# Loading the memory tokens in per-pair column slices, and moving the gate matmuls and their consumers one unit later

A Trainium2 kernel in raw Bass, reviewed for correctness before it was run.

## The reference

~~~python
import jax, jax.numpy as jnp
from jax import lax
import numpy as np
D_MODEL = 2048
BATCH = 1
SEQ = 256
DEPTH = 1
N_MEM = 256
WIDTH_A = D_MODEL
WIDTH_B = D_MODEL
MIX_WIDTH = WIDTH_A + WIDTH_B
HEAD_DIM = 128
N_HEADS_B = WIDTH_B // HEAD_DIM
CONV_WIDTH_A = 3
CONV_WIDTH_B = 4
LRU_C = 8.0
XATTN_HEADS = 4
XATTN_HEAD_DIM = D_MODEL // XATTN_HEADS
IN_COLS = 4 * WIDTH_A + 2 * WIDTH_B
RMS_EPS = 1e-6
kernel_name = "hymba_shortconv_rglru_memxattn"
def rms_norm(x, g):
    xf = x.astype(jnp.float32)
    y = xf * lax.rsqrt(jnp.mean(xf * xf, axis=-1, keepdims=True) + RMS_EPS)
    return (y * g.astype(jnp.float32)).astype(x.dtype)
def causal_depthwise_conv(u, w, b):
    k_width = w.shape[0]
    s = u.shape[1]
    up = jnp.pad(u, ((0, 0), (k_width - 1, 0), (0, 0)))
    y = b
    for k in range(k_width):
        y = y + up[:, k:k + s] * w[k]
    return y
def _lin_rec_combine(c1, c2):
    a1, b1 = c1
    a2, b2 = c2
    return a1 * a2, a2 * b1 + b2
def rg_lru(xc, w_r, b_r, w_i, b_i, lam):
    bsz, s, _ = xc.shape
    xh = xc.reshape(bsz, s, N_HEADS_B, HEAD_DIM)
    r_pre = jnp.einsum('bshi,hij->bshj', xh, w_r).reshape(bsz, s, WIDTH_B) + b_r
    i_pre = jnp.einsum('bshi,hij->bshj', xh, w_i).reshape(bsz, s, WIDTH_B) + b_i
    r = jax.nn.sigmoid(r_pre.astype(jnp.float32))
    i = jax.nn.sigmoid(i_pre.astype(jnp.float32))
    log_a = -LRU_C * r * jax.nn.softplus(-lam.astype(jnp.float32))
    a = jnp.exp(log_a)
    mult = jnp.sqrt(-jnp.expm1(2.0 * log_a))
    mult = mult.at[:, 0].set(1.0)
    u = mult * i * xc.astype(jnp.float32)
    _, h = lax.associative_scan(_lin_rec_combine, (a, u), axis=1)
    return h.astype(xc.dtype)
def memory_cross_attention(hn, mn, w_q, w_kv, w_o):
    bsz, s, _ = hn.shape
    m = mn.shape[1]
    q = (hn @ w_q).reshape(bsz, s, XATTN_HEADS, XATTN_HEAD_DIM)
    kv = mn @ w_kv
    k = kv[..., :D_MODEL].reshape(bsz, m, XATTN_HEADS, XATTN_HEAD_DIM)
    v = kv[..., D_MODEL:].reshape(bsz, m, XATTN_HEADS, XATTN_HEAD_DIM)
    scores = jnp.einsum('bshd,bmhd->bhsm', q, k).astype(jnp.float32) * (XATTN_HEAD_DIM ** -0.5)
    p = jax.nn.softmax(scores, axis=-1).astype(v.dtype)
    o = jnp.einsum('bhsm,bmhd->bshd', p, v).reshape(bsz, s, D_MODEL)
    return o @ w_o
def setup_inputs(seed: int = 0) -> dict:
    key = jax.random.key(seed)
    ks = jax.random.split(key, 24)
    f32 = jnp.float32
    nrm = lambda k, shape, scale: jax.random.normal(k, shape, f32) * scale
    a_base = jax.random.uniform(ks[10], (DEPTH, WIDTH_B), f32, 0.9, 0.999)
    return {
        "x": nrm(ks[0], (BATCH, SEQ, D_MODEL), 1.0),
        "mem": nrm(ks[1], (BATCH, N_MEM, D_MODEL), 1.0),
        "norm_mix_g": 1.0 + nrm(ks[2], (DEPTH, D_MODEL), 0.02),
        "w_in": nrm(ks[3], (DEPTH, D_MODEL, IN_COLS), D_MODEL ** -0.5),
        "conv_a_w": nrm(ks[4], (DEPTH, CONV_WIDTH_A, WIDTH_A), CONV_WIDTH_A ** -0.5),
        "conv_a_b": nrm(ks[5], (DEPTH, WIDTH_A), 0.01),
        "conv_b_w": nrm(ks[6], (DEPTH, CONV_WIDTH_B, WIDTH_B), CONV_WIDTH_B ** -0.5),
        "conv_b_b": nrm(ks[7], (DEPTH, WIDTH_B), 0.01),
        "w_rgate": nrm(ks[8], (DEPTH, N_HEADS_B, HEAD_DIM, HEAD_DIM), HEAD_DIM ** -0.5),
        "b_rgate": nrm(ks[9], (DEPTH, WIDTH_B), 0.01),
        "w_igate": nrm(ks[11], (DEPTH, N_HEADS_B, HEAD_DIM, HEAD_DIM), HEAD_DIM ** -0.5),
        "b_igate": nrm(ks[12], (DEPTH, WIDTH_B), 0.01),
        "lru_lambda": jnp.log(a_base) - jnp.log1p(-a_base),
        "w_out": nrm(ks[13], (DEPTH, MIX_WIDTH, D_MODEL), MIX_WIDTH ** -0.5),
        "norm_x_g": 1.0 + nrm(ks[14], (DEPTH, D_MODEL), 0.02),
        "norm_mem_g": 1.0 + nrm(ks[15], (DEPTH, D_MODEL), 0.02),
        "w_q": nrm(ks[16], (DEPTH, D_MODEL, D_MODEL), D_MODEL ** -0.5),
        "w_kv": nrm(ks[17], (DEPTH, D_MODEL, 2 * D_MODEL), D_MODEL ** -0.5),
        "w_o": nrm(ks[18], (DEPTH, D_MODEL, D_MODEL), D_MODEL ** -0.5),
        "norm_f_g": 1.0 + nrm(ks[19], (D_MODEL,), 0.02),
    }
def reference(x, mem, norm_mix_g, w_in, conv_a_w, conv_a_b, conv_b_w, conv_b_b,
              w_rgate, b_rgate, w_igate, b_igate, lru_lambda, w_out,
              norm_x_g, norm_mem_g, w_q, w_kv, w_o, norm_f_g):
    h = x
    for l in range(DEPTH):
        hn = rms_norm(h, norm_mix_g[l])
        proj = hn @ w_in[l]
        v_a, b_a, c_a, g_a, x_b, g_b = jnp.split(
            proj, np.cumsum([WIDTH_A] * 4 + [WIDTH_B])[:].tolist(), axis=-1)
        y_a = b_a * causal_depthwise_conv(c_a * v_a, conv_a_w[l], conv_a_b[l])
        y_a = y_a * jax.nn.silu(g_a)
        x_c = causal_depthwise_conv(x_b, conv_b_w[l], conv_b_b[l])
        y_b = rg_lru(x_c, w_rgate[l], b_rgate[l], w_igate[l], b_igate[l], lru_lambda[l])
        y_b = y_b * jax.nn.silu(g_b)
        h = h + jnp.concatenate([y_a, y_b], axis=-1) @ w_out[l]
        h = h + memory_cross_attention(rms_norm(h, norm_x_g[l]), rms_norm(mem, norm_mem_g[l]),
                                       w_q[l], w_kv[l], w_o[l])
    return rms_norm(h, norm_f_g)
_drawn_inputs = setup_inputs
def setup_inputs(seed=0):
    import zlib
    import numpy as np
    out = dict(_drawn_inputs(seed))
    spreads = {}
    factors = {'norm_mix_g': 3.364,
     'conv_a_b': 43.589,
     'conv_b_b': 57.664,
     'b_rgate': 64.0,
     'b_igate': 64.0,
     'norm_x_g': 28.575,
     'norm_mem_g': 27.149,
     'norm_f_g': 8.526}
    for name, (base, spread) in spreads.items():
        noise = np.random.default_rng([zlib.crc32(name.encode()), seed]).standard_normal(out[name].shape)
        drawn = base * np.exp(spread * noise) if base else spread * noise
        out[name] = __import__('jax').numpy.asarray(drawn.astype(out[name].dtype))
    for name, factor in factors.items():
        out[name] = (out[name] * factor).astype(out[name].dtype)
    return out
~~~

## The kernel before

This version passed the check below.

Parts that the change does not touch are left out, as marked.

~~~python
from contextlib import ExitStack
import numpy as np
import concourse.bass as bass
from concourse import mybir
from concourse.alu_op_type import AluOpType as ALU
F32 = mybir.dt.float32
F32R = mybir.dt.float32r
ACT = mybir.ActivationFunctionType
AX_X = mybir.AxisListType.X
P = 128
EPS = 1e-6
LRU_C = 8.0
HEADS = 4
def hybrid_layer(nc, x, mem, norm_mix_g, w_in, conv_a_w, conv_a_b, conv_b_w, conv_b_b,
                 w_rgate, b_rgate, w_igate, b_igate, lru_lambda, w_out,
                 norm_x_g, norm_mem_g, w_q, w_kv, w_o, norm_f_g, out):
    S, D = x.shape[1], x.shape[2]
    M = mem.shape[1]
    assert x.shape[0] == 1 and M == S and S == 2 * P
    TT = S // P
    KD = D // P
    KM = w_out.shape[1] // P
    UW = 1024
    PW = 256
    PK = UW // PW
    PU = KD // PK
    MW = 512
    MK = UW // MW
    MT = PW // P
    RING = 4
    HD = D // HEADS
    HC = HD // P
    SCORE_SCALE = float(HD) ** -0.5
    PAIRS = D // PW
    NG = D // MW
    KINDS = (4, 5, 0, 2, 1, 3)
    U_PAIR = len(KINDS) * PU
    U_OUT = PAIRS * U_PAIR
    U_GO = KM // MK
    U_K0 = U_OUT + NG * U_GO
    U_KH = (HD // PW) * PU
    U_V = KD // MK
    U_HEAD = U_KH + U_V + U_KH
    U_ATT = U_K0 + U_KH
    U_LAST = U_ATT + (HEADS - 1) * U_HEAD
    U_WO = U_LAST + U_KH + U_V
    U_END = U_WO + NG * U_V
    assert all(u % RING == 0 for u in (U_PAIR, U_OUT, U_GO, U_K0, U_KH, U_V, U_ATT, U_LAST, U_WO))
    xs = x[0].rearrange("(t p) d -> p t d", p=P)
    ms = mem[0].rearrange("(t p) d -> p t d", p=P)
    outs = out[0].rearrange("(t p) d -> p t d", p=P)
    rows = lambda w: w[0].rearrange("(k p) n -> p k n", p=P)
    win_r, wout_r, wq_r, wkv_r, wo_r = (rows(w) for w in (w_in, w_out, w_q, w_kv, w_o))
    with ExitStack() as ctx:
        def sb(name, shape, dt=F32, stack=ctx):
            return stack.enter_context(nc.sbuf_tensor(name, shape, dt))
        def sem(name):
            return ctx.enter_context(nc.semaphore(name))
# ... lines 59 to 69 left out
        TURNS_BEFORE = (range(0, 8), range(8, 12), range(12, 16), ())
        WEIGH_LAST = 2
        UNITS_AMID = (3, 7, 11, 15)
        SOFTPLUS_AMID = 7
        H_TURNS = (range(0, 2), range(2, 4), range(4, 6), range(6, 8), range(8, 11), range(11, 14), range(14, 16), ())
# ... lines 75 to 77 left out
        VN = {n: KD * k for k, n in enumerate(
            ["mix_g", "x_g", "mem_g", "aw0", "aw1", "aw2", "ab", "bw0", "bw1", "bw2", "bw3", "bb", "br", "bi", "lam"])}
        VN["decay"] = VN["lam"] + KD
        def v_(name, m):
            return vflat[:, VN[name] + m:VN[name] + m + 1] if isinstance(m, int) else vflat[:, bass.ds(m + VN[name], 1)]
        x_ss, x_ms = small[:, 50:54].rearrange("p (t n) -> p t n", t=2), small[:, 0:2]
        x_rt, x_rs = small[:, 2:4], small[:, 4:6]
# ... lines 85 to 91 left out
        acc = ctx.enter_context(nc.psum_tensor("acc", [P, 2, 2, 512], F32))
        aux = ctx.enter_context(nc.psum_tensor("aux", [P, 4, 512], F32))
# ... lines 94 to 96 left out
        hi_ready = sem("hi_ready")
        units_used = sem("units_used")
        acc_freed = sem("acc_freed")
        table_early = sem("table_early")
# ... lines 101 to 120 left out
        ga_silu, ya_ready, ya_hi, ya_lo = sem("ga_silu"), sem("ya_ready"), sem("ya_hi"), sem("ya_lo")
        mem_landed, mem_squared, mem_stat, mem_staged = (sem("mem_landed"), sem("mem_squared"), sem("mem_stat"),
                                                         sem("mem_staged"))
        h_squared, h_stat = sem("h_squared"), sem("h_stat")
# ... lines 125 to 131 left out
        with ExitStack() as with_mem:
            memb = sb("memb", [P, TT, D], stack=with_mem)
            with ExitStack() as first:
                xn = sb("xn", [P, TT, D], stack=first)
# ... lines 136 to 175 left out
        def _(sp_):
# ... lines 177 to 189 left out
            def unit(i, per, c, w, k0, nk, base, col, width):
# ... lines 191 to 196 left out
                dst = raw[:, c % RING, :].rearrange("p (k n) -> p k n", k=nk)
                src = w[:, k0:k0 + nk, bass.ds(first_column, width)]
                sp_.dma_start(dst, src).then_inc(raw_landed[c % RING], 16)
            with sp_.Fori(0, PAIRS) as i:
                for g, kind in enumerate(KINDS):
                    for q in range(PU):
                        unit(i, U_PAIR, g * PU + q, win_r, q * PK, PK, i * PW, kind * D, PW)
            with sp_.Fori(0, NG // 2) as i:
                for s in range(2):
                    for q in range(U_GO):
                        unit(i, 2 * U_GO, U_OUT + s * U_GO + q, wout_r, q * MK, MK, i * (2 * MW), s * MW, MW)
            def keys(i, per, u, base, col, w):
                for g in range(HD // PW):
                    for q in range(PU):
                        unit(i, per, u + g * PU + q, w, q * PK, PK, base, col + g * PW, PW)
            def values(i, per, u, base, col, w):
                for q in range(U_V):
# ... lines 214 to 223 left out
            for t in range(TT):
                for c in range(NG):
                    sp_.wait_ge((out_dve, out_act)[c % 2], t * (NG // 2) + c // 2 + 1)
                    cols = slice(c * MW, (c + 1) * MW)
                    sp_.dma_start(outs[:, t, cols], h[:, t, cols]).then_inc(stored, 16)
            sp_.wait_ge(stored, 16 * TT * NG)
        @block.gpsimd
        def _(pool):
            pool.memset(ident[:], 0.0).then_inc(ident_zero, 1)
            pool.wait_ge(ident_zero, 1)
            pool.affine_select(out=ident[:], in_=ident[:], compare_op=ALU.not_equal, fill=1.0, base=0,
                               pattern=[[-1, P]], channel_multiplier=1).then_inc(ident_ready, 1)
            def chain(ins):
                steps[0] += 1
                ins.then_inc(softplus_pool, 1)
                pool.wait_ge(softplus_pool, steps[0])
            def gate_weights(head):
                heads = slice(head, head + MT) if isinstance(head, int) else bass.ds(head, MT)
                for k, w in enumerate((w_rgate, w_igate)):
                    pool.dma_start(gw[:, k], w[0, heads].rearrange("m i j -> i m j")).then_inc(gate_w_landed, 16)
            pool.wait_ge(x_stat, 8)
            for c in range(D // 2, D, MW):
                nc.gpsimd.tensor_scalar(xn[:, 1, c:c + MW], h[:, 1, c:c + MW], x_rs[:, 1:2], None,
                                        ALU.mult).then_inc(x_scaled_pool, 1)
            gate_weights(0)
            z, den, inv, r, r2, poly, neg = (sp[:, k, :] for k in range(1, 8))
            lam = vflat[:, VN["lam"]:VN["lam"] + KD]
            steps = [0]
            pool.wait_ge(softplus_act, 2)
            chain(nc.gpsimd.tensor_scalar(den, z, 1.0, 2.0, ALU.mult, ALU.add))
            pool.wait_ge(softplus_dve, 1)
            chain(nc.gpsimd.tensor_tensor(r, z, inv, ALU.mult))
            chain(nc.gpsimd.tensor_tensor(r2, r, r, ALU.mult))
            chain(nc.gpsimd.tensor_scalar(poly, r2, 1.0 / 19, 1.0 / 17, ALU.mult, ALU.add))
            for k in range(15, 0, -2):
                chain(nc.gpsimd.tensor_tensor(poly, poly, r2, ALU.mult))
                chain(nc.gpsimd.tensor_scalar(poly, poly, 1.0, 1.0 / k, ALU.mult, ALU.add))
            chain(nc.gpsimd.tensor_tensor(poly, poly, r, ALU.mult))
            chain(nc.gpsimd.tensor_scalar(neg, lam, -1.0, 0.0, ALU.mult, ALU.max))
            chain(nc.gpsimd.tensor_scalar(neg, neg, LRU_C / 2, 0.0, ALU.mult, ALU.add))
            chain(nc.gpsimd.tensor_scalar(poly, poly, LRU_C, 0.0, ALU.mult, ALU.add))
            nc.gpsimd.tensor_tensor(vflat[:, VN["decay"]:VN["decay"] + KD], poly, neg, ALU.add).then_inc(decay_ready, 1)
            pool.wait_ge(units_used, PU)
            pool.dma_start(memb[:], ms).then_inc(mem_landed, 16)
            with pool.Fori(1, PAIRS) as i:
                pool.wait_ge(gates_done, i)
                gate_weights(i * MT)
            pool.wait_ge(turn_lo, 3 * KD)
            pool.dma_start(fg[:], norm_f_g.rearrange("(o d) -> o d", o=1).to_broadcast([P, D])).then_inc(fg_landed, 16)
        @block.tensor
        def _(pe):
            def project_unit(i, per, c, src, a, q):
                s = c % RING
                pe.wait_ge(raw_freed, i * per + c + 1 + RING)
                for kk in range(PK):
                    kc = q * PK + kk
                    for m in range(MT):
                        wh = w_hi[:, s, kk * PW + m * P:kk * PW + (m + 1) * P]
                        wl = w_lo[:, s, kk * PW + m * P:kk * PW + (m + 1) * P]
                        both = (acc[:, a, m, :], wh, src[:, kc].rearrange("p a b -> p (a b)"))
                        high = (acc[:, a, m, 0:S], wl, src[:, kc, 0, :])
                        last = kc == KD - 1
                        for o, l, r in ((high, both) if last else (both, high)):
                            mm = nc.tensor.matmul(o, l, r, start=kc == 0 and l is wh, stop=last and l is wh)
                mm.then_inc(units_used, 1)
            def mix_unit(i, per, c, src, a, q, nk, tiles=range(TT)):
                s = c % RING
                pe.wait_ge(raw_freed, i * per + c + 1 + RING)
                for kk in range(MK):
                    kc = q * MK + kk
                    wh, wl = (w[:, s, kk * MW:(kk + 1) * MW] for w in (w_hi, w_lo))
                    for t in tiles:
                        o = acc[:, a, t, :]
                        hi, lo = (src[:, kc, k, t * P:(t + 1) * P] for k in range(2))
                        nc.tensor.matmul(o, hi, wh, start=kc == 0, stop=False)
                        nc.tensor.matmul(o, hi, wl, start=False, stop=False)
                        mm = nc.tensor.matmul(o, lo, wh, start=False, stop=kc == nk - 1)
                if TT - 1 in tiles:
                    mm.then_inc(units_used, 1)
                return mm
            def turn(src, c):
                for t in range(TT):
                    mm = nc.tensor.transpose(aux[:, c % 4, t * P:(t + 1) * P], src[:, t, c * P:(c + 1) * P], ident[:])
                mm.then_inc(turn_done, 1)
            pe.wait_ge(ident_ready, 1)
            pe.wait_ge(vrows_landed, 16 * 11)
            for k in range(2):
                rows_k = P if k == 0 else (15 * KD - P)
                mm = nc.tensor.transpose(aux[:, 0, k * P:k * P + rows_k], vrows[0:rows_k, k, :], ident[0:rows_k, 0:rows_k])
            mm.then_inc(vec_turned, 1)
            def pair(i, first):
                for g in range(len(KINDS)):
                    pe.wait_ge(acc_freed, i * len(KINDS) + g + 1)
                    for q in range(PU):
                        c = g * PU + q
                        if first and c == 0:
                            pe.wait_ge(vec_ready, 1)
                        for k in (TURNS_BEFORE[c] if first and c < PU else ()):
                            if k % 4 == 0:
                                pe.wait_ge(x_scaled[0], k // 4 + 1)
                                if k < KD // 2:
                                    pe.wait_ge(x_scaled[1], k // 4 + 1)
                                else:
                                    pe.wait_ge(x_scaled_pool, (k - KD // 2) // 4 + 1)
                            if k >= 4:
                                pe.wait_ge(turn_lo, k - 3)
                            turn(xn, k)
                        if first and c < PU:
                            pe.wait_ge(turn_lo, (c + 1) * PK)
                        project_unit(i, U_PAIR, c, xT, g % 2, q)
                        if c == 7:
                            pe.wait_ge(gw_lo_ready, i + 1)
                            pe.wait_ge(xc_lo_ready, i + 1)
                            for k in range(2):
                                for m in range(MT):
                                    o = aux[:, k, m * S:(m + 1) * S]
                                    nc.tensor.matmul(o, gw_hi[:, k, m, :], xc_hi[:, m, :], start=True, stop=False)
                                    nc.tensor.matmul(o, gw_hi[:, k, m, :], xc_lo[:, m, :], start=False, stop=False)
                                    mm = nc.tensor.matmul(o, gw_lo[:, k, m, :], xc_hi[:, m, :], start=False, stop=True)
                            mm.then_inc(gates_done, 1)
            pair(0, True)
            with pe.Fori(1, PAIRS) as i:
                pair(i, False)
            G0 = PAIRS * len(KINDS)
            with pe.Fori(0, NG // 2) as i:
                for s in range(2):
                    pe.wait_ge(acc_freed, i * 2 + G0 + s + 1)
                    for q in range(U_GO):
                        if s == 0 and q == KD // MK - 1:
                            pe.wait_ge(ya_lo, PAIRS)
                        if s == 0 and q == U_GO - 1:
                            pe.wait_ge(yb_lo, PAIRS)
                        mix_unit(i, 2 * U_GO, U_OUT + s * U_GO + q, yT, s, q, KM)
                        if 4 <= q < 8:
                            if q == 4:
                                pe.wait_ge(mem_staged, i * 4 + 2 * s + 2)
                            pe.wait_ge(turn_lo, i * 8 + KD + 4 * s + (q - 4) - 3)
                            for t in range(TT):
                                mm = nc.tensor.transpose(aux[:, q - 4, t * P:(t + 1) * P],
                                                         stage[:, t, (q - 4) * P:(q - 3) * P], ident[:])
                            mm.then_inc(turn_done, 1)
            G0 += NG
            pe.wait_ge(turn_lo, 2 * KD)
            for g in range(2):
                pe.wait_ge(acc_freed, G0 + g + 1)
                for q in range(PU):
                    project_unit(0, 0, U_K0 + g * PU + q, xT, g, q)
                    for c in H_TURNS[g * PU + q]:
                        if c % 4 == 0:
                            pe.wait_ge(acc_freed, G0 - NG + c // 4 + 3)
# ... lines 374 to 445 left out
        def _(act):
            def high(i, per, c):
                s = c % RING
                act.wait_ge(raw_landed[s], i * (per // RING * 16) + (c // RING + 1) * 16)
                if c >= RING:
                    act.wait_ge(units_used, i * per + c + 1 - RING)
                nc.scalar.activation(w_hi[:, s, :], raw[:, s, :], ACT.Copy).then_inc(hi_ready, 1)
            act.wait_ge(raw_freed, RING)
            nc.scalar.activation(start[:, 2:3], start[:, 0:1], ACT.Sqrt).then_inc(table_early, 1)
            for t in range(TT):
                act.wait_ge(x_landed[t][0], 16)
                nc.scalar.activation(junk[:, t], h[:, t, 0:D // 2], ACT.Square,
                                     accum_out=x_ss[:, t, 0:1]).then_inc(x_stat, 1)
            act.wait_ge(x_stat, 6)
            nc.scalar.activation(x_rt, x_ms, ACT.Sqrt).then_inc(x_stat, 1)
            act.wait_ge(x_stat, 8)
            for c in range(0, D // 2, MW):
                nc.scalar.activation(xn[:, 1, c:c + MW], h[:, 1, c:c + MW], ACT.Copy,
                                     scale=x_rs[:, 1:2]).then_inc(x_scaled[1], 1)
            act.wait_ge(vec_ready, 1)
            def turned_high(dst, gain, count, bank):
                act.wait_ge(turn_done, count)
                nc.scalar.activation(dst, aux[:, bank, 0:S], ACT.Copy, scale=gain).then_inc(turn_hi, 1)
            def softplus_exp():
                lam = vflat[:, VN["lam"]:VN["lam"] + KD]
                nc.scalar.activation(sp[:, 0, :], lam, ACT.Abs).then_inc(softplus_act, 1)
                act.wait_ge(softplus_act, 1)
                nc.scalar.activation(sp[:, 1, :], sp[:, 0, :], ACT.Exp, scale=-1.0).then_inc(softplus_act, 1)
            for c in range(KD):
                turned_high(xT[:, c, 0, :], v_("mix_g", c), c + 1, c % 4)
                if c in UNITS_AMID:
                    high(0, 0, UNITS_AMID.index(c))
                if c == SOFTPLUS_AMID:
                    softplus_exp()
            def copy_half(dst, a, freed):
                act.wait_ge(acc_freed, freed)
                nc.scalar.activation(dst[:], acc[:, a, :, S:2 * S], ACT.Copy).then_inc(half_ready, 1)
            with act.Fori(0, PAIRS) as i:
                for c in range(U_PAIR):
                    high(i, U_PAIR, c + RING)
                    g = c // PU
                    if c % PU == PU - 1:
                        copy_half(half, g % 2, i * len(KINDS) + 2 + g)
                    if c == 4:
                        act.wait_ge(gate_w_landed, i * 32 + 32)
                        nc.scalar.activation(gw_hi[:], gw[:], ACT.Copy).then_inc(gw_hi_ready, 1)
                    if c == 5:
                        act.wait_ge(conv_b_step, i * 8 + 8)
                        nc.scalar.activation(xc_hi[:], xc[:], ACT.Copy).then_inc(xc_hi_ready, 1)
                    if c == 8:
                        act.wait_ge(gates_done, i + 1)
                        for m in range(MT):
                            nc.scalar.activation(t2[:, m, :], aux[:, 0, m * S:(m + 1) * S], ACT.Sigmoid,
                                                 bias=v_("br", i * MT + m)).then_inc(gate_sig, 1)
                            nc.scalar.activation(ig[:, m, :], aux[:, 1, m * S:(m + 1) * S], ACT.Sigmoid,
                                                 bias=v_("bi", i * MT + m)).then_inc(gate_sig, 1)
                        act.wait_ge(gate_sig, i * 4 + 4)
                        act.wait_ge(decay_ready, 1)
                        for m in range(MT):
                            nc.scalar.activation(t2[:, m, :], t2[:, m, :], ACT.Tanh,
                                                 scale=v_("decay", i * MT + m)).then_inc(tanh_ready, 1)
                    if c == 9:
                        act.wait_ge(acc_freed, i * len(KINDS) + 4)
                        nc.scalar.activation(g_sig[:], g_pre[:], ACT.Sigmoid).then_inc(gb_sig, 1)
                    if c == 12:
                        act.wait_ge(q_ready, i + 1)
                        nc.scalar.activation(qq[:], qq[:], ACT.Sqrt, scale=-4.0).then_inc(mult_ready, 1)
                    if c in (16, 20):
                        t = (c - 16) // 4
                        if c == 16:
                            act.wait_ge(mem_landed, 16)
                        nc.scalar.activation(aux[:, 2 + t, 0:PW], memb[:, t, bass.ds(i * PW, PW)], ACT.Square,
                                             accum_out=m_ss[:, t, bass.ds(i, 1)]).then_inc(mem_squared, 1)
                        act.wait_ge(mem_squared, i * TT + t + 1)
                    if c == 15:
                        act.wait_ge(yb_ready, i + 1)
                        nc.scalar.activation(yT[:, bass.ds(i * MT + KD, MT), 0, :], qq[:], ACT.Copy).then_inc(yb_hi, 1)
                    if c == 23:
                        act.wait_ge(acc_freed, i * len(KINDS) + 8)
                        nc.scalar.activation(g_sig[:], g_pre[:], ACT.Sigmoid).then_inc(ga_sig, 1)
                        act.wait_ge(ya_ready, i + 1)
                        nc.scalar.activation(yT[:, bass.ds(i * MT, MT), 0, :], va[:], ACT.Copy).then_inc(ya_hi, 1)
            HALVES = PAIRS * len(KINDS)
            act.wait_ge(mem_stat, 2)
            nc.scalar.activation(m_rt, m_rs, ACT.Sqrt).then_inc(mem_stat, 1)
            with act.Fori(0, NG // 2) as i:
                for s in range(2):
                    for q in range(U_GO):
                        c = U_OUT + s * U_GO + q
                        high(i, 2 * U_GO, c + RING)
                        if 5 <= q < 9:
                            k = q - 5
                            turned_high(xT[:, bass.ds(i * 8 + 4 * s + k, 1), 0, :].rearrange("p a b -> p (a b)"),
                                        v_("mem_g", i * 8 + 4 * s + k), i * 8 + KD + 4 * s + k + 1, k)
                        if q == U_GO - 1:
                            act.wait_ge(acc_freed, i * 2 + HALVES + s + 3)
                            for t in range(TT):
                                nc.scalar.activation(junk_a[:], h[:, t, bass.ds(i * (2 * MW) + s * MW, MW)], ACT.Square,
                                                     accum_out=h_ss[:, t, bass.ds(i * 2 + s, 1)]).then_inc(h_squared, 1)
                                act.wait_ge(h_squared, i * 4 + 2 * s + t + 1)
            def split_half(a, freed, dst, halves, unit=None):
                if not isinstance(halves, int) or halves > 0:
                    act.wait_ge(kq_lo, halves)
                copy_half(half_k, a, freed)
                if unit is not None:
                    high(*unit)
                act.wait_ge(acc_freed, freed + 1)
                nc.scalar.activation(dst, half_k[:], ACT.Copy).then_inc(kq_hi, 1)
            for c in range(U_KH):
                for k in H_TURNS[c]:
# ... lines 556 to 581 left out
            def heads_out(head):
                act.wait_ge(pv_done, head + 1)
                for b in range(2):
                    o = oT[:, bass.ds(head * HC + 2 * b, 2), 0, :] if not isinstance(head, int) else \
                        oT[:, head * HC + 2 * b:head * HC + 2 * b + 2, 0, :]
                    nc.scalar.activation(o, aux[:, 2 + b, :].rearrange("p (a b) -> p a b", a=2), ACT.Copy).then_inc(o_hi, 1)
            G0 = HALVES + NG + 2
            with act.Fori(0, HEADS - 1) as i:
                queries_values(i, U_HEAD, U_ATT, i * 5 + G0, i)
                for c in range(U_KH):
                    unit = (i, U_HEAD, U_ATT + U_KH + U_V + c + RING)
                    if c in (PU - 1, 2 * PU - 1):
                        g = c // PU
                        act.wait_ge(units_used, i * U_HEAD + U_ATT + U_KH + U_V + c + 1)
                        split_half(1 - g, i * 5 + G0 + 3 + 2 + g, k_hi[:, 2 * g:2 * g + 2, :], i * 4 + 4 + g, unit)
                    else:
# ... lines 598 to 618 left out
            for t in range(TT):
# ... lines 620 to 626 left out
                for c in range(1, NG, 2):
                    cols = slice(c * MW, (c + 1) * MW)
                    nc.scalar.activation(h[:, t, cols], memb[:, t, cols], ACT.Copy, scale=f_rs[:, t:t + 1]).then_inc(out_act, 1)
        @block.vector
        def _(dve):
# ... lines 632 to 661 left out
                if c == SOFTPLUS_AMID + 4:
                    dve.wait_ge(softplus_pool, 1)
                    v.reciprocal(sp[:, 3, :], sp[:, 2, :]).then_inc(softplus_dve, 1)
            v.memset(xb[:, :, 0:3], 0.0).then_inc(pads_zero, 1)
            v.memset(cv[:, :, 0:2], 0.0).then_inc(pads_zero, 1)
            dve.wait_ge(pads_zero, 2)
            def add_half(dst, a, halves, half_tile, ready=None):
                dve.wait_ge(half_ready, halves)
                v.tensor_tensor(dst, acc[:, a, :, 0:S], half_tile[:], ALU.add).then_inc(acc_freed, 1)
            NK = len(KINDS)
            with dve.Fori(0, PAIRS) as i:
                def freed(g):
                    dve.wait_ge(acc_freed, i * NK + g + 3)
                for c in range(U_PAIR):
                    low(i, U_PAIR, c + RING)
                    if c == 3:
                        add_half(xb[:, :, 3:S + 3], 0, i * NK + 1, half)
                        freed(0)
                    if c in (3, 4):
                        for k in range(2 * (c - 3), 2 * (c - 3) + 2):
                            for m in range(MT):
                                if k == 0:
                                    v.tensor_scalar(xc[:, m, :], xb[:, m, 0:S], v_("bw0", i * MT + m),
                                                    v_("bb", i * MT + m), ALU.mult, ALU.add).then_inc(conv_b_step, 1)
                                else:
                                    dve.wait_ge(conv_b_step, i * 8 + MT * (k - 1) + m + 1)
                                    v.scalar_tensor_tensor(out=xc[:, m, :], in0=xb[:, m, k:k + S],
                                                           scalar=v_(f"bw{k}", i * MT + m), in1=xc[:, m, :],
                                                           op0=ALU.mult, op1=ALU.add).then_inc(conv_b_step, 1)
                    if c == 5:
                        dve.wait_ge(gw_hi_ready, i + 1)
                        v.tensor_tensor(gw_lo[:], gw[:], gw_hi[:].bitcast(F32), ALU.subtract).then_inc(gw_lo_ready, 1)
                    if c == 6:
                        dve.wait_ge(decay_ready, 1)
                        dve.wait_ge(xc_hi_ready, i + 1)
                        v.tensor_tensor(xc_lo[:], xc[:], xc_hi[:].bitcast(F32), ALU.subtract).then_inc(xc_lo_ready, 1)
                    if c == 7:
                        dve.wait_ge(half_ready, i * NK + 2)
                        v.tensor_tensor(g_pre[:], acc[:, 1, :, 0:S], half[:], ALU.add).then_inc(acc_freed, 1)
                    if c == 9:
                        dve.wait_ge(tanh_ready, i * 2 + 2)
                        v.tensor_scalar(dd[:], t2[:], 1.0, None, ALU.add).then_inc(d1_ready, 1)
                        dve.wait_ge(d1_ready, i + 1)
                        v.reciprocal(dd[:], dd[:]).then_inc(d_ready, 1)
                    if c == 11:
                        dve.wait_ge(d_ready, i + 1)
                        v.tensor_tensor(ss[:], t2[:], dd[:], ALU.mult).then_inc(s_ready, 1)
                        dve.wait_ge(s_ready, i + 1)
                        v.scalar_tensor_tensor(out=qq[:], in0=ss[:], scalar=1.0, in1=ss[:], op0=ALU.subtract,
                                               op1=ALU.mult).then_inc(q_ready, 1)
                        v.tensor_scalar(aa[:], ss[:], -2.0, 1.0, ALU.mult, ALU.add).then_inc(a_ready, 1)
                        v.tensor_tensor(ig[:], ig[:], xc[:], ALU.mult).then_inc(ixc_ready, 1)
                    if c == 11:
                        add_half(va[:], 0, i * NK + 3, half)
                    if c == 13:
                        dve.wait_ge(mult_ready, i + 1)
                        v.memset(qq[:, :, 0:1], 1.0).then_inc(mult_first, 1)
                        dve.wait_ge(mult_first, i + 1)
                        dve.wait_ge(ixc_ready, i + 1)
                        v.tensor_tensor(ig[:], ig[:], qq[:], ALU.mult).then_inc(u_ready, 1)
                        dve.wait_ge(u_ready, i + 1)
                        dve.wait_ge(a_ready, i + 1)
                        for m in range(MT):
                            v.tensor_tensor_scan(dd[:, m, :], aa[:, m, :], ig[:, m, :], 0.0, ALU.mult,
                                                 ALU.add).then_inc(scanned, 1)
                    if c == 14:
                        dve.wait_ge(gb_sig, i + 1)
                        v.tensor_tensor(g_pre[:], g_pre[:], g_sig[:], ALU.mult).then_inc(gb_silu, 1)
                        dve.wait_ge(gb_silu, i + 1)
                        dve.wait_ge(scanned, i * 2 + 2)
                        v.tensor_tensor(qq[:], dd[:], g_pre[:], ALU.mult).then_inc(yb_ready, 1)
                    if c == 15:
                        ky = bass.ds(i * MT + KD, MT)
                        dve.wait_ge(yb_hi, i + 1)
                        v.tensor_tensor(yT[:, ky, 1, :], qq[:], yT[:, ky, 0, :].bitcast(F32), ALU.subtract).then_inc(yb_lo, 1)
                    if c == 15:
                        add_half(ca[:], 1, i * NK + 4, half)
                        freed(3)
                        v.tensor_tensor(cv[:, :, 2:S + 2], ca[:], va[:], ALU.mult).then_inc(cv_ready, 1)
# ... lines 741 to 758 left out
                    if c == 23:
# ... lines 760 to 766 left out
                        v.tensor_tensor(va[:], va[:], g_sig[:], ALU.mult).then_inc(ya_ready, 1)
                        ky = bass.ds(i * MT, MT)
                        dve.wait_ge(ya_hi, i + 1)
                        v.tensor_tensor(yT[:, ky, 1, :], va[:], yT[:, ky, 0, :].bitcast(F32), ALU.subtract).then_inc(ya_lo, 1)
# ... lines 771 to 778 left out
            with dve.Fori(0, NG // 2) as i:
                for s in range(2):
                    cols = bass.ds(i * (2 * MW) + s * MW, MW)
                    for q in range(U_GO):
                        c = U_OUT + s * U_GO + q
                        low(i, 2 * U_GO, c + RING)
                        if q == 2:
                            dve.wait_ge(turn_done, i * 8 + KD + 4 * s)
                            for t in range(TT):
                                v.tensor_scalar(stage[:, t, :], memb[:, t, cols], m_rs[:, t:t + 1], None,
                                                ALU.mult).then_inc(mem_staged, 1)
                        if 5 <= q < 9:
                            k = q - 5
                            kc = bass.ds(i * 8 + 4 * s + k, 1)
                            turned_low(xT[:, kc, 1, :].rearrange("p a b -> p (a b)"),
                                       xT[:, kc, 0, :].rearrange("p a b -> p (a b)"),
                                       v_("mem_g", i * 8 + 4 * s + k), i * 8 + KD + 4 * s + k + 1, k)
                        if q == U_GO - 1:
                            dve.wait_ge(units_used, i * (2 * U_GO) + c + 1)
                            v.tensor_tensor(h[:, :, cols], acc[:, s], h[:, :, cols], ALU.add).then_inc(acc_freed, 1)
            G0 += NG
            def stat(total, parts, mean, count_sem, first, wait):
# ... lines 801 to 855 left out
            def heads_out(head):
                for b in range(2):
                    kc = slice(head * HC + 2 * b, head * HC + 2 * b + 2) if isinstance(head, int) else bass.ds(head * HC + 2 * b, 2)
                    dve.wait_ge(o_hi, head * 2 + b + 1)
                    v.tensor_tensor(oT[:, kc, 1, :], aux[:, 2 + b, :].rearrange("p (a b) -> p a b", a=2),
# ... lines 861 to 875 left out
            for n in range(NG):
                for q in range(U_V):
# ... lines 878 to 882 left out
                    if q == U_V - 1 and n < NG - 1:
                        dve.wait_ge(units_used, u + 1)
                        cols = slice(n * MW, (n + 1) * MW)
                        v.tensor_tensor(h[:, :, cols], acc[:, (n + 1) % 2], h[:, :, cols], ALU.add).then_inc(acc_freed, 1)
                        if n == 0:
                            dve.wait_ge(fg_landed, 16)
                        dve.wait_ge(acc_freed, G0 + 3 + n + 3)
                        for t in range(TT):
                            v.tensor_tensor(memb[:, t, cols], h[:, t, cols], fg[:, cols], ALU.mult).then_inc(gained, 1)
            n = NG - 1
            cols = slice(n * MW, D)
            for t in range(TT):
                if t == 0:
                    dve.wait_ge(first_tile, 1)
                else:
                    dve.wait_ge(units_used, U_END)
                v.tensor_tensor(h[:, t, cols], acc[:, (n + 1) % 2, t], h[:, t, cols], ALU.add).then_inc(h_last, 1)
                dve.wait_ge(h_last, t + 1)
                v.tensor_tensor(memb[:, t, cols], h[:, t, cols], fg[:, cols], ALU.mult).then_inc(gained, 1)
                dve.wait_ge(o_squared, n * TT + t + 1)
                v.tensor_reduce(f_s1[:, t:t + 1], f_ss[:, t], AX_X, ALU.add).then_inc(f_stat, 1)
# ... lines 904 to 909 left out
                for c in range(0, NG, 2):
                    oc = slice(c * MW, (c + 1) * MW)
                    v.tensor_scalar(h[:, t, oc], memb[:, t, oc], f_rs[:, t:t + 1], None, ALU.mult).then_inc(out_dve, 1)
_INS = ['x', 'mem', 'norm_mix_g', 'w_in', 'conv_a_w', 'conv_a_b', 'conv_b_w', 'conv_b_b', 'w_rgate', 'b_rgate',
        'w_igate', 'b_igate', 'lru_lambda', 'w_out', 'norm_x_g', 'norm_mem_g', 'w_q', 'w_kv', 'w_o', 'norm_f_g']
def kernel(**inputs):
# ... lines 916 to 919 left out
    for name in _INS:
        a = np.ascontiguousarray(inputs[name])
        arrays[f"in_{name}_dram"] = a
        args.append(nc.dram_tensor(f"in_{name}_dram", a.shape, mybir.dt.from_np(a.dtype), kind="ExternalInput").ap())
    shape = np.shape(inputs["x"])
    out = nc.dram_tensor("out_0_dram", shape, F32, kind="ExternalOutput").ap()
# ... lines 926 to 929 left out
~~~

## The change

The single large load of `memb` is split into eight 256-column slices. Each is issued by the Pool queue, all but the first beside the gate weights of its pair, so the memory traffic spreads over the projection phase instead of competing with the weight stream at one point. ACT then waits only for the slice it is about to square. The gate matmuls, the sigmoid and tanh work and the first DVE step after them each move one unit later, which gives the conv and split chain more slack before PE needs its results.

~~~diff
--- before.py
+++ after.py
@@ -262,13 +262,17 @@
             chain(nc.gpsimd.tensor_scalar(neg, lam, -1.0, 0.0, ALU.mult, ALU.max))
             chain(nc.gpsimd.tensor_scalar(neg, neg, LRU_C / 2, 0.0, ALU.mult, ALU.add))
             chain(nc.gpsimd.tensor_scalar(poly, poly, LRU_C, 0.0, ALU.mult, ALU.add))
             nc.gpsimd.tensor_tensor(vflat[:, VN["decay"]:VN["decay"] + KD], poly, neg, ALU.add).then_inc(decay_ready, 1)
-            pool.wait_ge(units_used, PU)
-            pool.dma_start(memb[:], ms).then_inc(mem_landed, 16)
+            def mem_columns(i):
+                cols = bass.ds(i * PW, PW)
+                pool.dma_start(memb[:, :, cols], ms[:, :, cols]).then_inc(mem_landed, 16)
+            pool.wait_ge(units_used, 2 * PU)
+            mem_columns(0)
             with pool.Fori(1, PAIRS) as i:
                 pool.wait_ge(gates_done, i)
                 gate_weights(i * MT)
+                mem_columns(i)
             pool.wait_ge(turn_lo, 3 * KD)
             pool.dma_start(fg[:], norm_f_g.rearrange("(o d) -> o d", o=1).to_broadcast([P, D])).then_inc(fg_landed, 16)
         @block.tensor
         def _(pe):
@@ -330,9 +334,9 @@
                             turn(xn, k)
                         if first and c < PU:
                             pe.wait_ge(turn_lo, (c + 1) * PK)
                         project_unit(i, U_PAIR, c, xT, g % 2, q)
-                        if c == 7:
+                        if c == 8:
                             pe.wait_ge(gw_lo_ready, i + 1)
                             pe.wait_ge(xc_lo_ready, i + 1)
                             for k in range(2):
                                 for m in range(MT):
@@ -491,9 +495,9 @@
                         nc.scalar.activation(gw_hi[:], gw[:], ACT.Copy).then_inc(gw_hi_ready, 1)
                     if c == 5:
                         act.wait_ge(conv_b_step, i * 8 + 8)
                         nc.scalar.activation(xc_hi[:], xc[:], ACT.Copy).then_inc(xc_hi_ready, 1)
-                    if c == 8:
+                    if c == 9:
                         act.wait_ge(gates_done, i + 1)
                         for m in range(MT):
                             nc.scalar.activation(t2[:, m, :], aux[:, 0, m * S:(m + 1) * S], ACT.Sigmoid,
                                                  bias=v_("br", i * MT + m)).then_inc(gate_sig, 1)
@@ -503,18 +507,18 @@
                         act.wait_ge(decay_ready, 1)
                         for m in range(MT):
                             nc.scalar.activation(t2[:, m, :], t2[:, m, :], ACT.Tanh,
                                                  scale=v_("decay", i * MT + m)).then_inc(tanh_ready, 1)
-                    if c == 9:
+                    if c == 10:
                         act.wait_ge(acc_freed, i * len(KINDS) + 4)
                         nc.scalar.activation(g_sig[:], g_pre[:], ACT.Sigmoid).then_inc(gb_sig, 1)
                     if c == 12:
                         act.wait_ge(q_ready, i + 1)
                         nc.scalar.activation(qq[:], qq[:], ACT.Sqrt, scale=-4.0).then_inc(mult_ready, 1)
                     if c in (16, 20):
                         t = (c - 16) // 4
                         if c == 16:
-                            act.wait_ge(mem_landed, 16)
+                            act.wait_ge(mem_landed, i * 16 + 16)
                         nc.scalar.activation(aux[:, 2 + t, 0:PW], memb[:, t, bass.ds(i * PW, PW)], ACT.Square,
                                              accum_out=m_ss[:, t, bass.ds(i, 1)]).then_inc(mem_squared, 1)
                         act.wait_ge(mem_squared, i * TT + t + 1)
                     if c == 15:
@@ -697,9 +701,9 @@
                         v.tensor_tensor(xc_lo[:], xc[:], xc_hi[:].bitcast(F32), ALU.subtract).then_inc(xc_lo_ready, 1)
                     if c == 7:
                         dve.wait_ge(half_ready, i * NK + 2)
                         v.tensor_tensor(g_pre[:], acc[:, 1, :, 0:S], half[:], ALU.add).then_inc(acc_freed, 1)
-                    if c == 9:
+                    if c == 10:
                         dve.wait_ge(tanh_ready, i * 2 + 2)
                         v.tensor_scalar(dd[:], t2[:], 1.0, None, ALU.add).then_inc(d1_ready, 1)
                         dve.wait_ge(d1_ready, i + 1)
                         v.reciprocal(dd[:], dd[:]).then_inc(d_ready, 1)
~~~

## The check

The check is the build for the chip, then a run in the instruction-level simulator with its race detector on. The run must end, and the outputs must be finite and agree with the reference within bounds. The ways it can end:

A. it passes
B. a data race: two accesses to the same memory (SBUF, PSUM or DRAM) that nothing orders, a PSUM bank conflict among them
C. a semaphore race: a wait that different increments can meet, or an increment or clear that is not ordered with a wait and can change what the wait sees
D. deadlock or hang: instructions wait on each other for ever, whether the build finds the cycle, the simulator stops, or the run times out
E. NaN or inf turns up in an output or on the way
F. wrong values: finite, but they differ from the reference by more than the check allows
G. a read of memory that was never written or still holds another tile's data, or an access out of bounds
H. the build refuses the kernel: no space, an operand or instruction that the hardware rules do not allow, or a check of the builder such as low-precision accumulation
I. the chip stops the program with an error

## The review, before the run

The constants are PAIRS = 8, U_PAIR = 24, PU = RING = 4, PW = 256 and MT = TT = 2.

**`mem_landed` (least trusted).** Before the change one DMA raised it by 16 and every wait asked for 16. Now eight DMAs each add 16 to the same semaphore, and ACT asks for partial totals: `act.wait_ge(mem_landed, i * 16 + 16)` at c == 16.

Slice 0 is issued after `pool.wait_ge(units_used, 2 * PU)`, that is, after unit 7. Slice 1 is issued after `pool.wait_ge(gates_done, i)` with i = 1. PE raises that count at c == 8 of pair 0, eight units before ACT's wait at c == 16.

Nothing makes Pool wait for slice 0 to land, or for ACT to have passed its wait, before it issues slice 1. When ACT asks for 16, up to 32 increments may be on the way from two DMAs.

The pattern repeats. Slice i+1 is gated by the gates of pair i at c == 8, and slice i is awaited in pair i at c == 16. Slice i+2 needs the gates of pair i+1, which follow ACT's passage, so exactly two slices can be in flight.

Being on one Pool queue does not order their completion. The Trainium skill, "DMA: Bandwidth & Descriptors", says a DMA's sixteen increments come from engines that finish independently. It adds that two in-flight DMAs sharing a semaphore can satisfy a partial wait before the earlier one has fully landed. Eight increments from each slice would meet `>= 16`, and ACT would then square columns of `memb` not yet written.

The rest of the shown code avoids this. `raw_landed[c % RING]` has one semaphore per slot, and `x_landed[t][0]` is split by piece. `gate_w_landed` is awaited only at `i * 32 + 32`, the full total, and its next pair of DMAs is issued only after `gates_done`. `stored` is awaited only at its total. A detector that checks which increments can meet a wait should object here.

**Gate matmuls at c == 8: no cycle found.** PE unit 8 needs `acc_freed` ≥ 6i+3, from DVE c == 3. It also needs `raw_freed` for unit 8, from DVE's `low` at c == 4. `gw_lo` comes from DVE c == 5 and `xc_lo` from DVE c == 6, which needs ACT c == 5. None waits for `gates_done`.

ACT at c == 9 first runs `high` for unit 13, needing `units_used` ≥ 10 in pair 0. Unit 9 follows the gates on PE. DVE at c == 10 needs `hi` 14 and `tanh_ready` 2i+2, both reached without it. ACT c == 12 waits for `q_ready`, raised by DVE c == 11 before its own `add_half`.

**PSUM.** Gates write aux banks 0 and 1. The group 2 accumulation now open around them is in `acc`, in other banks. The squares use aux 2 and 3. ACT's gate reads finish through `gate_sig` before later units can release PE to the next pair's gates.

**SBUF reuse.** `gw` is overwritten after `gates_done`, which implies `gw_lo_ready`. `t2`, `ig` and `dd` keep their order relative to c == 11, 13 and 14. `g_sig` at c == 10 waits for `acc_freed` 6i+4 (DVE c == 7), after DVE's use of it in the previous pair, and is read at c == 14 behind `gb_sig`.

**Pool order.** `decay_ready` is raised before the new `units_used` wait, and no unit below 8 needs the memory load. No deadlock there.

**Shapes and coverage.** Eight slices of [128, 2, 256] cover all 2048 columns once, and the ACT read uses the same columns. The last slice waits for `gates_done` 7, which is reached. `bass.ds(0, PW)` with a Python integer and a register offset on the SBUF side of a DMA are small build risks.

**Numerics.** Arithmetic is unchanged.

Giving alternate slices separate semaphores, or holding slice i+1 until slice i has landed, would close the main hole.

A 23%, B 7%, C 61%, D 2%, E 1%, F 1%, G 1%, H 3%, I 1%.

Forecast: C.

## The result

The version failed with a semaphore race.

~~~text
SemaphoreRace: Activation (I-6534) waits for semaphore $164 mem_landed >= 16, which can be met by Pool (I-930) (incremented it to 16) and also by Pool (I-951) (incremented it to 32): on hardware the wait may pass after either.
~~~

## The repair

A later version passed the same check. Against the failing version:

~~~diff
--- before.py
+++ after.py
@@ -265,18 +265,19 @@
             nc.gpsimd.tensor_tensor(vflat[:, VN["decay"]:VN["decay"] + KD], poly, neg, ALU.add).then_inc(decay_ready, 1)
             def mem_columns(i):
                 cols = bass.ds(i * PW, PW)
                 pool.dma_start(memb[:, :, cols], ms[:, :, cols]).then_inc(mem_landed, 16)
             pool.wait_ge(units_used, 2 * PU)
             mem_columns(0)
             with pool.Fori(1, PAIRS) as i:
                 pool.wait_ge(gates_done, i)
                 gate_weights(i * MT)
+                pool.wait_ge(mem_squared, i * TT)
                 mem_columns(i)
             pool.wait_ge(turn_lo, 3 * KD)
             pool.dma_start(fg[:], norm_f_g.rearrange("(o d) -> o d", o=1).to_broadcast([P, D])).then_inc(fg_landed, 16)
         @block.tensor
         def _(pe):
             def project_unit(i, per, c, src, a, q):
                 s = c % RING
                 pe.wait_ge(raw_freed, i * per + c + 1 + RING)
                 for kk in range(PK):
~~~

## Why

**The fault.** The new helper sends every slice to one semaphore: `pool.dma_start(memb[:, :, cols], ms[:, :, cols]).then_inc(mem_landed, 16)`. It is called once as `mem_columns(0)` and then in each of the seven trips of `with pool.Fori(1, PAIRS) as i:`. ACT waits for running totals, `act.wait_ge(mem_landed, i * 16 + 16)` at `c == 16` of each pair. The old version had one DMA, so a wait for 16 could be met in only one way.

**The order of events.** Pool issues slice 0 after `pool.wait_ge(units_used, 2 * PU)`, that is, after unit 7. It then enters the loop with i = 1. It passes `pool.wait_ge(gates_done, i)` once PE has raised `gates_done` at `c == 8` of pair 0, issues the gate weights, and issues slice 1. ACT reaches its first wait on `mem_landed` only at `c == 16` of pair 0. Nothing makes Pool wait for ACT to pass that wait before it issues slice 1.

The numbers in the message fit this. In the lines shown only `mem_columns` raises `mem_landed`, so the first DMA takes it to 16 and the second to 32. The wait for 16 is the i = 0 trip of ACT's loop. Pool's I-930 is then `mem_columns(0)`, and I-951 is `mem_columns(i)` in the trip with i = 1. The increment to 32 is ordered neither after the wait for 16 nor after the increment to 16, so either can meet it. Pairs 1 to 6 have the same shape with larger totals, while the wait of pair 7 has no later slice behind it; the message names only this case.

**The repair.** One line is added before `mem_columns(i)`: `pool.wait_ge(mem_squared, i * TT)`. ACT raises `mem_squared` twice per pair, in the squares at `c == 16` and `c == 20`. The count reaches 2i once both squares of pair i − 1 are done. Those squares follow ACT's wait for 16i in program order. Slice i, which takes `mem_landed` to 16(i + 1), is therefore issued only after the wait for 16i has passed. Each wait then has exactly one increment that can meet it, and at most one slice is in flight.

This is a cure and not a silenced check: the second DMA can no longer lend its engine completions to the first DMA's wait. It adds no cycle by the lines shown. The squares of pair i − 1 need slice i − 1, not slice i. `gate_weights(i * MT)` stands before the new wait, so the gates of pair i are not held by it. Slice i is first wanted at `c == 16` of pair i.

**What has nothing to do with it.** The gate matmuls moved to `c == 8`, ACT's sigmoid and tanh moved to `c == 9`, `g_sig` moved to `c == 10`, and the DVE step moved to `c == 10`. The repair leaves all of them as they are and that version passes. The shift does move the issue of slice 1 by one unit, but with the old placement slice 1 could still be issued before ACT's wait at `c == 16` (not run).

**Not settled.** The message reports a possible order, not a wrong number. No run shows whether ACT would have read unwritten columns.

## On a chip

It could do harm on a chip: the Trainium skill, "DMA: Bandwidth & Descriptors", says two DMAs in flight on one semaphore can meet a partial wait before the first has fully landed, and reports stale partitions from this on trn2. ACT could then square columns of `memb` that have not arrived, giving a wrong mean square for the memory norm with no error raised. Whether the timing here would ever produce it is not run, since by ACT's wait both slices may well have landed.

## The review in hindsight

The review named the fault and the letter. The deciding step was placing both sides in unit numbers: slice 1 is released by `gates_done` "at c == 8 of pair 0, eight units before ACT's wait at c == 16", followed by "up to 32 increments may be on the way from two DMAs". The contrast with `gate_w_landed`, which in the lines shown is awaited only at a count that needs both DMAs of the pair, separated a safe shared semaphore from this one.

The closing remedy says that "holding slice i+1 until slice i has landed, would close the main hole". A Pool wait on `mem_landed` would protect the data. It would not order the increment to 32 after ACT's wait for 16, but it would order it after the increment to 16. The repair that passed waits on `mem_squared`, which proves that ACT has gone past its wait. Neither of the review's two remedies was run.

## What to carry to other kernels

When one DMA is split into several that share a semaphore, list for each partial wait every increment, not already covered by an earlier wait, that may be issued before the waiter has passed. If together they exceed what the wait still needs, and the issuer did not wait for one to land before issuing the next, the wait does not say which transfer landed, even on a single queue. Hold the next DMA behind a signal that the waiter raises after its wait, as `mem_squared` does here; the skill's own remedy is one semaphore per slot in flight. A gate that can open before the waiter has passed, as `gates_done` can here, does not order the increment with the wait.
